# A change to a kernel

A Trainium2 kernel in Tile. Each change is traced through the code before it is run; then its result is given, and at the end why.

## The inputs

From the reference program:

~~~python
D_MODEL = 1024
BATCH = 1
SEQ = 256
DEPTH = 2
DEC_BATCH = 8
DEC_SEQ = 4
PAST_LEN = 2048
PAGE_SIZE = 128
HEAD_DIM = 64
A_WIDTH = D_MODEL // 2
N_HEADS = A_WIDTH // HEAD_DIM
DECAY_LORA = max(32, int(round(1.8 * D_MODEL ** 0.5 / 32)) * 32)
AAA_LORA = max(32, int(round(1.8 * D_MODEL ** 0.5 / 32)) * 32)
GATE_LORA = max(32, int(round(0.6 * D_MODEL ** 0.8 / 32)) * 32)
A_PROJ = 3 * A_WIDTH + DECAY_LORA + AAA_LORA + GATE_LORA
A_SPLITS = (A_WIDTH, 2 * A_WIDTH, 3 * A_WIDTH, 3 * A_WIDTH + DECAY_LORA, 3 * A_WIDTH + DECAY_LORA + AAA_LORA)
GN_EPS = 64e-5
POOL_WINDOWS = (2, 4, 8, 16)
N_POOL_GROUPS = len(POOL_WINDOWS)
B_WIDTH = D_MODEL // 2
POOL_GW = B_WIDTH // N_POOL_GROUPS
POOL_HIST = max(POOL_WINDOWS) - 1
P_TOTAL = A_PROJ + B_WIDTH
D_FF = 256 * ((8 * D_MODEL // 3 + 255) // 256)
N_SUB = 3
NORM_EPS = 1e-6
kernel_name = "rwkv7_pool_gated_hybrid_step"
_drawn_inputs = setup_inputs
def setup_inputs(seed: int = 0) -> dict:
    key = jax.random.key(seed)
    ks = iter(jax.random.split(key, 48))
    def nrm(shape, scale):
        return jax.random.normal(next(ks), shape, jnp.float32) * scale
    D = D_MODEL
    return {
        "x_prompt": nrm((BATCH, SEQ, D), 1.0),
        "x_sample": nrm((DEC_BATCH, DEC_SEQ, D), 1.0),
        "state_wkv": nrm((DEPTH, DEC_BATCH, N_HEADS, HEAD_DIM, HEAD_DIM), 0.3),
        "state_shift": nrm((DEPTH, DEC_BATCH, 1, A_PROJ), 1.0),
        "state_pool": nrm((DEPTH, DEC_BATCH, POOL_HIST, B_WIDTH), 1.0),
        "c_prompt": nrm((BATCH, D), 1.0),
        "c_sample": nrm((DEC_BATCH, D), 1.0),
        "norm_g": 1.0 + nrm((DEPTH, N_SUB, D), 0.05),
        "w_mod": nrm((DEPTH, D, 3 * N_SUB * D), 0.5 * D ** -0.5),
        "b_mod": nrm((DEPTH, 3 * N_SUB * D), 0.02),
        "w_ffn_in": nrm((DEPTH, 2, D, 2 * D_FF), D ** -0.5),
        "w_ffn_out": nrm((DEPTH, 2, D_FF, D), D_FF ** -0.5),
        "w_in": nrm((DEPTH, D, P_TOTAL), D ** -0.5),
        "mu_shift": jax.random.uniform(next(ks), (DEPTH, A_PROJ), jnp.float32),
        "w0": -1.0 + nrm((DEPTH, A_WIDTH), 1.0),
        "w2": nrm((DEPTH, DECAY_LORA, A_WIDTH), DECAY_LORA ** -0.5),
        "a0": nrm((DEPTH, A_WIDTH), 0.5),
        "a2": nrm((DEPTH, AAA_LORA, A_WIDTH), AAA_LORA ** -0.5),
        "g2": nrm((DEPTH, GATE_LORA, A_WIDTH), GATE_LORA ** -0.5),
        "k_k": 0.85 + nrm((DEPTH, A_WIDTH), 0.05),
        "k_a": 1.0 + nrm((DEPTH, A_WIDTH), 0.05),
        "r_k": nrm((DEPTH, N_HEADS, HEAD_DIM), 0.1),
        "ln_x_w": 1.0 + nrm((DEPTH, A_WIDTH), 0.05),
        "ln_x_b": nrm((DEPTH, A_WIDTH), 0.02),
        "w_pool": nrm((DEPTH, N_POOL_GROUPS, POOL_GW, POOL_GW), POOL_GW ** -0.5),
        "pool_scale": 1.0 + nrm((DEPTH, B_WIDTH), 0.1),
        "w_br_a": nrm((DEPTH, A_WIDTH, D), A_WIDTH ** -0.5),
        "w_br_b": nrm((DEPTH, B_WIDTH, D), B_WIDTH ** -0.5),
        "w_gate": nrm((DEPTH, D, 2 * D), D ** -0.5),
        "b_gate": nrm((DEPTH, 2 * D), 0.02),
        "w_out": nrm((DEPTH, D, D), D ** -0.5),
        "final_g": 1.0 + nrm((D,), 0.05),
    }
def setup_inputs(seed=0):
    import zlib
    import numpy as np
    out = dict(_drawn_inputs(seed))
    spreads = {}
    factors = {'ln_x_w': 8.0, 'ln_x_b': 21.539, 'b_gate': 8.0, 'pool_scale': 2.992}
    for name, (base, spread) in spreads.items():
        noise = np.random.default_rng([zlib.crc32(name.encode()), seed]).standard_normal(out[name].shape)
        drawn = base * np.exp(spread * noise) if base else spread * noise
        out[name] = __import__('jax').numpy.asarray(drawn.astype(out[name].dtype))
    for name, factor in factors.items():
        out[name] = (out[name] * factor).astype(out[name].dtype)
    return out
~~~

## The kernel

This version passes the check below. Parts that the changes do not touch are left out, as marked.

~~~python
import math
from contextlib import ExitStack
import numpy as np
import concourse.bass as bass
import concourse.tile as tile
from concourse import mybir
F32 = mybir.dt.float32
F32R = mybir.dt.float32r
AF = mybir.ActivationFunctionType
ALU = mybir.AluOpType
AX = mybir.AxisListType
PSUM = bass.MemoryType.PSUM
P = 128
D = 1024
KD = 8
TP = 256
NB = 8
TS = 4
NS = NB * TS
NT = TP + NS
DEPTH = 2
H = 8
HP = 4
CH = 64
NCH = TP // CH
DFF = 2816
KF = DFF // P
A_PROJ = 1824
NPA = 15
HIST = 15
WINDOWS = (2, 4, 8, 16)
PEXT = HIST + TP + NB * (HIST + TS)
SEXT = 1 + TP + NB * (TS + 1)
NC9 = 1 + NB
GN_EPS = 64e-5
NORM_EPS = 1e-6
C_DECAY = math.exp(-0.5)
IN_TILES = (
    [("la", 12)] + [("k", 4 + i) for i in range(4)] + [("r", i) for i in range(4)]
    + [("v", 8 + i) for i in range(4)] + [("gl", 13), ("gl", 14)]
    + [("pool", 15 + i) for i in range(4)]
)
SLOT = 16
STRIP = 8
def ffn_order(l, f):
    o = [("fi", l, f, m, k) for k in range(KD) for m in (0, KF, 1, KF + 1)]
    for j in range(2, KF):
        for m in (j, KF + j):
            o += [("fi", l, f, m, k) for k in range(KD)]
    o += [("fo", l, f, m, k) for m in range(KD) for k in range(KF)]
    return o
def mixer_order(l):
    o = [("in", l, 0, m, k) for k in range(KD) for m in range(4)]
    o += [("in", l, 0, m, k) for m in range(4, len(IN_TILES)) for k in range(KD)]
    for m in range(KD):
        o += [("ga", l, 0, KD + m, k) for k in range(KD)]
        o += [("bb", l, 0, m, k) for k in range(4)]
    o += [("ga", l, 0, m, k) for m in range(KD) for k in range(KD)]
    o += [("ba", l, 0, m, k) for m in range(KD) for k in range(4)]
    for h in range(2):
        o += [("wo", l, 0, m, k) for k in range(KD) for m in range(4 * h, 4 * h + 4)]
    return o
def weight_order():
    o = []
    for l in range(DEPTH):
        o += ffn_order(l, 0) + mixer_order(l) + ffn_order(l, 1)
    return o
PARAMS = [("norm_g", 24), ("b_mod", 72), ("mu", 15), ("w0", 4), ("a0", 4), ("k_k", 4), ("k_a", 4),
# ... lines 69 to 73 left out
NPAR = _o
CONSTS = [("ident", 128), ("bones", 128), ("cm", 128), ("ones", 128), ("hsel", 32), ("hb", 512),
# ... lines 76 to 81 left out
NCST = _o
def make_consts():
    c = np.zeros((P, NCST), np.float32)
    def put(name, a):
        o, w = COFF[name]
        c[: a.shape[0], o:o + w] = a.reshape(a.shape[0], w)
    p = np.arange(P)
    put("ident", np.eye(P, dtype=np.float32))
    same = (p[:, None] // 64 == p[None, :] // 64).astype(np.float32)
    put("bones", same)
    put("cm", np.eye(P, dtype=np.float32) - same / 64.0)
# ... lines 93 to 101 left out
    s, t = p % 64, np.arange(64)
    put("maskp", np.stack([s[:, None] < t, s[:, None] <= t], 1).astype(np.float32))
    s, t = p % 32, np.arange(32)
    blk = s[:, None] // TS == t // TS
    put("masks", np.stack([blk & (s[:, None] < t), blk & (s[:, None] <= t)], 1).astype(np.float32))
    put("bmask", ((p % 32)[:, None] // TS == np.arange(NB)).astype(np.float32))
    put("id32", ((p % 32)[:, None] == np.arange(32)).astype(np.float32))
    put("sel", ((p % 32)[:, None] == np.arange(NC9)).astype(np.float32))
    sc = np.ones(NT, np.float32)
    sc[0:TP:CH] = 0.0
# ... lines 112 to 115 left out
    put("eps", np.full((P, 1), NORM_EPS, np.float32))
    put("gneps", np.full((P, 1), GN_EPS, np.float32))
    return c
class Kernel:
    def __init__(self, ctx, tc, io):
        self.ctx, self.tc, self.nc, self.io = ctx, tc, tc.nc, io
        self.order = weight_order()
        self.wpos = 0
        self.nstrips = len(self.order) // STRIP
        self.raw, self.hl = {}, {}
        self.next_slot, self.next_split = 0, 0
        self.psn = 0
        self.fill = []
    def pool(self, name, bufs=1, **kw):
        return self.ctx.enter_context(self.tc.tile_pool(name=name, bufs=bufs, **kw))
    def load_slot(self):
        s = self.next_slot
        if s * SLOT >= len(self.order):
            return
        t = self.p_raw.tile([P, SLOT * P], F32, tag="raw", name=f"raw{s}")
        self.nc.sync.dma_start(out=t, in_=self.io["wflat"][s])
        self.raw[s] = t
        self.next_slot += 1
    def split_strip(self):
        j = self.next_split
        if j >= self.nstrips:
            return
        s, o = divmod(j * STRIP, SLOT)
        while self.next_slot <= s:
            self.load_slot()
        src = self.raw[s][:, o * P:(o + STRIP) * P]
        wh = self.p_hl.tile([P, STRIP * P], F32R, tag="wh", name=f"wh{j}")
        wl = self.p_hl.tile([P, STRIP * P], F32R, tag="wl", name=f"wl{j}")
        self.nc.scalar.copy(wh, src)
        self.nc.vector.tensor_tensor(out=wl, in0=src, in1=wh.bitcast(F32), op=ALU.subtract)
        self.hl[j] = (wh, wl)
        self.next_split += 1
        if o + STRIP == SLOT:
            del self.raw[s]
            self.load_slot()
    def weight(self, key):
        assert self.order[self.wpos] == key, (self.order[self.wpos], key)
        j, o = divmod(self.wpos, STRIP)
        while self.next_split <= min(j + self.AHEAD, self.nstrips - 1):
            self.split_strip()
        for x in [x for x in self.hl if x < j]:
            del self.hl[x]
        self.wpos += 1
        wh, wl = self.hl[j]
        return wh[:, o * P:(o + 1) * P], wl[:, o * P:(o + 1) * P]
    def mm3(self, ps, key, xh, xl, start, stop):
        wh, wl = self.weight(key)
        mm = self.nc.tensor.matmul
        mm(ps, wh, xh, start=start, stop=False)
        mm(ps, wh, xl, start=False, stop=False)
        mm(ps, wl, xh, start=False, stop=stop)
    def ps_mm(self):
        return self.p_mm.tile([P, 512], F32, tag="mm", name="psmm")
    def ps_wk(self):
        return self.p_wk.tile([P, 512], F32, tag="wk", name="pswk")
    def ps_any(self):
        self.psn += 1
        return self.ps_mm() if self.psn % 2 else self.ps_wk()
    def cst(self, name, rows=P):
        o, w = COFF[name]
        return self.consts[:rows, o:o + w]
    def par(self, l, name, i=None):
        o, w = POFF[name]
        if i is None:
            return self.params[l][:, o:o + w]
        return self.params[l][:, o + i:o + i + 1]
    def run_fill(self, n=1):
        for _ in range(n):
            while self.fill:
                try:
                    next(self.fill[0])
                    break
                except StopIteration:
                    self.fill.pop(0)
            else:
                return
    def drain_fill(self):
        while self.fill:
            self.run_fill()
    def load_mod(self, l, nb):
        t = []
        for h in range(2):
            m = self.p_raw.tile([P, 4, 512], F32, tag="raw", name=f"modw{l}_{nb}_{h}")
            self.nc.sync.dma_start(out=m, in_=self.io["wmod"][l, nb, h])
            t.append(m)
        return t
    def mod_rows(self, l, nb):
        nc = self.nc
        w = self.load_mod(l, nb)
        ps = self.ps_mm()
        for k in range(KD):
            q = k % 4
            nc.tensor.matmul(ps[32 * q:32 * q + 32, :], self.csilu[:, k, :], w[k // 4][:, k % 4, :],
                             start=(k < 4), stop=(k >= 4))
        rows = self.p_rows.tile([P, 512], F32, tag="rows", name="rows")
        nc.vector.tensor_copy(rows, ps)
        return rows
    def mod_cols(self, l, nb, rows):
        nc = self.nc
        ps = self.ps_mm()
        for j in range(4):
            nc.tensor.matmul(ps[:, 9 * j:9 * j + 9], rows[:, 128 * j:128 * j + 128], self.cst("sel"),
                             start=True, stop=True)
        o = POFF["b_mod"][0] + 4 * nb
        nc.vector.tensor_tensor(
            out=self.mod[l][:, 4 * nb:4 * nb + 4, :], in0=ps[:, 0:36].rearrange("p (j c) -> p j c", j=4),
            in1=self.params[l][:, o:o + 4].unsqueeze(2).to_broadcast([P, 4, NC9]), op=ALU.add)
        if nb % 2 == 0:
            return
        slot = nb // 2
        m = self.mod[l][:, 8 * slot:8 * slot + 8, :]
        if slot in (1, 4, 7):
            g = self.par(l, "norm_g")[:, 8 * (slot // 3):8 * (slot // 3) + 8]
            nc.vector.scalar_tensor_tensor(
                out=m, in0=m, scalar=1.0, in1=g.unsqueeze(2).to_broadcast([P, 8, NC9]),
                op0=ALU.add, op1=ALU.mult)
        elif slot in (2, 8):
            nc.vector.tensor_scalar(m, m, 0.5, None, op0=ALU.mult)
    def mod_stream(self, l, blocks):
        prev = None
        for nb in blocks:
            rows = self.mod_rows(l, nb)
            yield
            if prev is not None:
                self.mod_cols(l, *prev)
                yield
            prev = (nb, rows)
        self.mod_cols(l, *prev)
        yield
    def square(self, k):
        nc = self.nc
        x = self.x[:, k, :]
        if k == 0:
            self.ss = self.p_nrm.tile([P, NT], F32, tag="ss", name="ss")
            nc.gpsimd.tensor_tensor(out=self.ss, in0=x, in1=x, op=ALU.mult)
        elif k < KD - 1:
            t = self.p_nrm.tile([P, NT], F32, tag="sq", name="sq")
            nc.gpsimd.tensor_tensor(out=t, in0=x, in1=x, op=ALU.mult)
            nc.gpsimd.tensor_tensor(out=self.ss, in0=self.ss, in1=t, op=ALU.add)
        else:
            self.sq7 = self.p_nrm.tile([P, NT], F32, tag="sq7", name="sq7")
            nc.scalar.activation(out=self.sq7, in_=x, func=AF.Square)
    def rstd(self):
        nc = self.nc
        ps = self.ps_any()
        nc.tensor.matmul(ps[:, :NT], self.cst("ones"), self.ss, start=True, stop=False)
        nc.tensor.matmul(ps[:, :NT], self.cst("ones"), self.sq7, start=False, stop=True)
        r = self.p_nrm.tile([P, NT], F32, tag="rstd", name="rstd")
        nc.scalar.activation(out=r, in_=ps[:, :NT], func=AF.Sqrt, scale=1.0 / D, bias=self.cst("eps"))
        nc.vector.reciprocal(out=r, in_=r)
        return r
    def bc(self, m):
        return m[:, 1:NC9].unsqueeze(2).to_broadcast([P, NB, TS])
    def smp(self, ap):
        return ap.rearrange("p (b t) -> p b t", b=NB)
    def modnorm(self, l, sub):
        nc = self.nc
        r = self.rstd()
        uh = self.p_u.tile([P, KD, NT], F32R, tag="uh", name="uh")
        ul = self.p_u.tile([P, KD, NT], F32R, tag="ul", name="ul")
        for k in range(KD):
            sh = self.mod[l][:, 8 * (3 * sub) + k, :]
            g1 = self.mod[l][:, 8 * (3 * sub + 1) + k, :]
            t = self.p_nrm.tile([P, NT], F32, tag="xn", name="xn", bufs=2)
# ... lines 285 to 293 left out
    def split(self, src, hi, lo):
        self.nc.scalar.copy(hi, src)
        self.nc.vector.tensor_tensor(out=lo, in0=src, in1=hi.bitcast(F32), op=ALU.subtract)
    def residual(self, l, slot, m, ps):
        nc = self.nc
        x = self.x[:, m, :]
        g = self.mod[l][:, 8 * slot + m, :]
        nc.vector.scalar_tensor_tensor(out=x[:, :TP], in0=ps[:, :TP], scalar=g[:, 0:1], in1=x[:, :TP],
                                       op0=ALU.mult, op1=ALU.add)
        t = self.p_nrm.tile([P, NS], F32, tag="rs", name="rs", bufs=2)
        nc.vector.tensor_tensor(out=self.smp(t), in0=self.smp(ps[:, TP:NT]), in1=self.bc(g), op=ALU.mult)
        nc.vector.tensor_tensor(out=x[:, TP:], in0=x[:, TP:], in1=t, op=ALU.add)
        self.square(m)
    def ffn(self, l, f, nfill):
        nc = self.nc
        uh, ul = self.modnorm(l, 0 if f == 0 else 2)
        with self.tc.tile_pool(name=f"ffn{l}{f}", bufs=1) as ph:
            hh = ph.tile([P, KF, NT], F32R, tag="hh", name="hh")
            hl = ph.tile([P, KF, NT], F32R, tag="hlo", name="hl")
            def gated(j, pg, pu):
                s = ph.tile([P, NT], F32, tag="sg", name="sg", bufs=2)
                nc.scalar.activation(out=s, in_=pg[:, :NT], func=AF.Silu)
                h = ph.tile([P, NT], F32, tag="h", name="h", bufs=2)
                nc.vector.tensor_tensor(out=h, in0=s, in1=pu[:, :NT], op=ALU.mult)
                self.split(h, hh[:, j, :], hl[:, j, :])
            first = [self.ps_any() for _ in range(4)]
            for k in range(KD):
                for i, m in enumerate((0, KF, 1, KF + 1)):
                    self.mm3(first[i][:, :NT], ("fi", l, f, m, k), uh[:, k, :], ul[:, k, :], k == 0, k == KD - 1)
            gated(0, first[0], first[1])
# ... lines 324 to 332 left out
            for m in range(KD):
                ps = self.ps_any()
                for k in range(KF):
                    self.mm3(ps[:, :NT], ("fo", l, f, m, k), hh[:, k, :], hl[:, k, :], k == 0, k == KF - 1)
                self.residual(l, 2 if f == 0 else 8, m, ps)
            self.run_fill(nfill)
    def mixer(self, l):
        nc = self.nc
        tc = self.tc
        V, S, G, T = nc.vector, nc.scalar, nc.gpsimd, nc.tensor
        uh, ul = self.modnorm(l, 1)
        es = ExitStack()
        pl = es.enter_context(tc.tile_pool(name=f"mx{l}", bufs=1))
        def f4(name):
            return pl.tile([P, HP, NT], F32, tag=name, name=name)
        AR = pl.tile([P, HP, NCH, 2, CH], F32, tag="AR", name="AR")
        ARs = pl.tile([P, HP, 2, NS], F32, tag="ARs", name="ARs")
        BKs = pl.tile([P, HP, 2, NS], F32, tag="BKs", name="BKs")
        xk, xv, aa, bv, ex = f4("xk"), f4("xv"), f4("aa"), f4("bv"), f4("ex")
        sgl = pl.tile([P, 2, NT], F32, tag="sgl", name="sgl")
        gam = pl.tile([P, HP, NCH + NB], F32, tag="gam", name="gam")
        t2 = pl.tile([P, KD, NT], F32, tag="t2", name="t2")
        gA = pl.tile([P, KD, NT], F32, tag="gA", name="gA")
        shs = pl.tile([P, NPA, NB], F32, tag="shs", name="shs")
        sho = pl.tile([P, NPA, NC9], F32, tag="sho", name="sho")
        mu1 = pl.tile([P, NPA], F32, tag="mu1", name="mu1")
        ka1 = pl.tile([P, HP], F32, tag="ka1", name="ka1")
        nc.scalar.dma_start(out=shs, in_=self.io["shift"][l])
        V.tensor_scalar(mu1, self.par(l, "mu"), -1.0, 1.0, op0=ALU.mult, op1=ALU.add)
        V.tensor_scalar(ka1, self.par(l, "k_a"), -1.0, 1.0, op0=ALU.mult, op1=ALU.add)
        pe_cm = tc.tile_pool(name=f"mxe{l}", bufs=1)
        pe = pe_cm.__enter__()
        def e4(name):
            return pe.tile([P, HP, NT], F32, tag=name, name=name)
        xr, sig, cs, ep, en = e4("xr"), e4("sig"), e4("cs"), e4("ep"), e4("en")
        lora = pe.tile([P, 512], F32, tag="lora", name="lora")
        wpl = pe.tile([P, 4, P], F32, tag="wpl", name="wpl")
        nc.scalar.dma_start(out=lora, in_=self.io["lora"][l])
        nc.scalar.dma_start(out=wpl, in_=self.io["wpool"][l])
        xla = pe.tile([P, NT], F32, tag="xla", name="xla")
        th = pe.tile([64, NT], F32, tag="th", name="th")
        poolo = pe.tile([P, 4, NC9, HIST], F32, tag="poolo", name="poolo")
        def shifted(i, ps, dst):
            ext = pe.tile([P, SEXT], F32, tag="ext", name="ext", bufs=3)
# ... lines 377 to 389 left out
        def pooled(g, ps):
            w = WINDOWS[g]
            px = pe.tile([P, PEXT], F32, tag="px", name="px", bufs=2)
            pxs = px[:, HIST + TP:].rearrange("p (b t) -> p b t", b=NB)
            G.memset(px[:, 0:HIST], 0.0)
            nc.scalar.dma_start(out=poolo[:, g, 1:, :], in_=self.io["poolh"][l][:, g])
            G.tensor_copy(pxs[:, :, 0:HIST], poolo[:, g, 1:, :])
            S.copy(px[:, HIST:HIST + TP], ps[:, :TP])
            S.copy(pxs[:, :, HIST:], self.smp(ps[:, TP:NT]))
            cur, d = px, 1
            while d < w:
                nx = pe.tile([P, PEXT], F32, tag="pw", name="pw", bufs=2)
# ... lines 402 to 404 left out
            dd = pe.tile([P, NT], F32, tag="dd", name="dd", bufs=2)
# ... lines 406 to 416 left out
        def pool_out(g, dd):
            ps = self.ps_mm()
            T.matmul(ps[:, :NT], wpl[:, g, :], dd, start=True, stop=True)
            yb = pe.tile([P, NT], F32, tag="yb", name="yb", bufs=2)
            S.activation(out=yb, in_=ps[:, :NT], func=AF.Copy, scale=self.par(l, "pool_scale", g))
            self.split(yb, ybh[:, g, :], ybl[:, g, :])
        def lora_mm(which):
            for j in range(4):
                ps = self.ps_wk()
                rows = slice(0, 64) if which == "w" else slice(64, 128)
                rhs = th if which == "w" else xla[64:128, :]
                T.matmul(ps[:, :NT], lora[rows, 128 * j:128 * j + 128], rhs, start=True, stop=True)
                dst, b = (sig, "w0") if which == "w" else (aa, "a0")
                S.activation(out=dst[:, j, :], in_=ps[:, :NT], func=AF.Sigmoid, bias=self.par(l, b, j))
        dds = {}
        def project(m, ps):
            name, i = IN_TILES[m]
            if name == "la":
                shifted(i, ps, xla)
                S.activation(out=th, in_=xla[0:64, :], func=AF.Tanh)
            elif name in "krv":
                shifted(i, ps, {"k": xk, "r": xr, "v": xv}[name][:, i % 4, :])
            elif name == "gl":
                shifted(i, ps, sgl[:, i - 13, :])
                S.activation(out=sgl[:, i - 13, :], in_=sgl[:, i - 13, :], func=AF.Sigmoid)
            else:
                dds[i - 15] = pooled(i - 15, ps)
        def strip_in(m):
            ps = self.ps_mm()
            for k in range(KD):
                self.mm3(ps[:, :NT], ("in", l, 0, m, k), uh[:, k, :], ul[:, k, :], k == 0, k == KD - 1)
            project(m, ps)
        def st_decay():
            for j in range(HP):
                V.tensor_tensor_scan(out=cs[:, j, :], data0=self.cst("scan"), data1=sig[:, j, :], initial=0.0,
                                     op0=ALU.mult, op1=ALU.add)
            S.activation(out=en, in_=cs, func=AF.Exp, scale=C_DECAY)
            S.activation(out=ep, in_=cs, func=AF.Exp, scale=-C_DECAY)
            V.tensor_tensor(out=ex, in0=cs, in1=sig, op=ALU.subtract)
            S.activation(out=ex, in_=ex, func=AF.Exp, scale=-C_DECAY)
            V.tensor_copy(gam[:, :, 0:NCH], ep[:, :, CH - 1:TP:CH])
            V.tensor_copy(gam[:, :, NCH:], ep[:, :, TP + TS - 1:NT:TS])
        kk = cs
        def st_kk():
# ... lines 461 to 467 left out
            rn = pe.tile([8, NT], F32, tag="rn", name="rn")
# ... lines 469 to 475 left out
        def st_k():
            for j in range(HP):
                S.activation(out=sig[:, j, :], in_=aa[:, j, :], func=AF.Identity,
                             scale=self.par(l, "k_a", j), bias=ka1[:, j:j + 1])
            V.tensor_tensor(out=xk, in0=xk, in1=sig, op=ALU.mult)
        def st_ab():
            V.tensor_tensor(out=aa, in0=aa, in1=kk, op=ALU.mult)
            V.scalar_tensor_tensor(out=ex, in0=kk, scalar=-1.0, in1=ex, op0=ALU.mult, op1=ALU.mult)
            for j in range(HP):
                G.tensor_copy(AR[:, j, :, 0, :], ex[:, j, :TP].rearrange("p (c t) -> p c t", c=NCH))
            G.tensor_copy(ARs[:, :, 0, :], ex[:, :, TP:])
            V.tensor_tensor(out=aa, in0=aa, in1=en, op=ALU.mult)
        def st_bonus():
            for j in range(HP):
                V.scalar_tensor_tensor(out=sig[:, j, :], in0=xr[:, j, :], scalar=self.par(l, "r_k", j),
                                       in1=xk[:, j, :], op0=ALU.mult, op1=ALU.mult)
                ps = self.ps_wk()
                T.matmul(ps[:, :NT], self.cst("bones"), sig[:, j, :], start=True, stop=True)
                V.tensor_tensor(out=bv[:, j, :], in0=xv[:, j, :], in1=ps[:, :NT], op=ALU.mult)
        def st_rk():
            V.tensor_tensor(out=xk, in0=xk, in1=en, op=ALU.mult)
            for j in range(HP):
                V.tensor_tensor(out=AR[:, j, :, 1, :], in0=xr[:, j, :TP].rearrange("p (c t) -> p c t", c=NCH),
                                in1=ep[:, j, :TP].rearrange("p (c t) -> p c t", c=NCH), op=ALU.mult)
            V.tensor_tensor(out=ARs[:, :, 1, :], in0=xr[:, :, TP:], in1=ep[:, :, TP:], op=ALU.mult)
            G.tensor_copy(BKs[:, :, 0, :], aa[:, :, TP:])
            G.tensor_copy(BKs[:, :, 1, :], xk[:, :, TP:])
# ... lines 503 to 526 left out
        ybh = pe.tile([P, 4, NT], F32R, tag="en", name="ybh")
        ybl = pe.tile([P, 4, NT], F32R, tag="ep", name="ybl")
# ... lines 529 to 532 left out
        def gate_b():
            for m in range(KD):
# ... lines 535 to 539 left out
                gb = pe.tile([P, NT], F32, tag="gb", name="gb", bufs=2)
# ... lines 541 to 550 left out
        def gate_a():
            for m in range(KD):
                ps = self.ps_mm()
                for k in range(KD):
                    self.mm3(ps[:, :NT], ("ga", l, 0, m, k), uh[:, k, :], ul[:, k, :], k == 0, k == KD - 1)
                    if k == 3:
                        yield
                S.activation(out=gA[:, m, :], in_=ps[:, :NT], func=AF.Sigmoid, bias=self.par(l, "b_gate", m))
                yield
        for _ in gate_b():
# ... lines 561 to 564 left out
        pw_cm = tc.tile_pool(name=f"mxw{l}", bufs=1)
        pw = pw_cm.__enter__()
        tm = {n: pw.tile([P, 2, 512], F32, tag=f"tm{n}", name=f"tm{n}") for n in "ABKV"}
        MB = pw.tile([P, 2, 2, HP, 2, CH], F32, tag="MB", name="MB")
        MK = pw.tile([P, 2, 2, HP, 2, CH], F32, tag="MK", name="MK")
        UV = pw.tile([P, HP, 64], F32, tag="UV", name="UV")
        BKT = pw.tile([P, HP, 64], F32, tag="BKT", name="BKT")
        BKhs = pw.tile([P, HP, 2, NS], F32, tag="BKhs", name="BKhs")
        SCs = pw.tile([P, HP, 2, NS], F32, tag="SCs", name="SCs")
        AS = pw.tile([P, HP, 64], F32, tag="AS", name="AS")
        Xs = pw.tile([P, HP, 64], F32, tag="Xs", name="Xs")
        Gs = pw.tile([P, HP, NS], F32, tag="Gs", name="Gs")
        Mc = pw.tile([P, 16, 32], F32, tag="Mc", name="Mc")
        Gc = pw.tile([P, 16, 32], F32, tag="Gc", name="Gc")
        Tc = pw.tile([P, 16, 32], F32, tag="Tc", name="Tc")
# ... lines 580 to 594 left out
        ps = self.ps_wk()
# ... lines 596 to 609 left out
        def substitute():
            for s in range(31):
                n = 31 - s
                sh = pw.tile([P, 16, 32], F32, tag="sh", name="sh", bufs=2)
                V.stream_shuffle(sh[:, :, :n], Mc[:, :, s + 1:], [s] * 32)
                V.tensor_tensor(out=sh[:, :, :n], in0=sh[:, :, :n],
                                in1=Gc[:, :, s:s + 1].to_broadcast([P, 16, n]), op=ALU.mult)
                V.tensor_tensor(out=Gc[:, :, s + 1:], in0=Gc[:, :, s + 1:], in1=sh[:, :, :n], op=ALU.add)
                yield
        def substitute_s():
            g5 = Gs.rearrange("p h (b t) -> p h b t", b=NB)
            for s in range(TS - 1):
                sh = pw.tile([P, 16, 32], F32, tag="sh", name="sh", bufs=2)[:, :HP, :]
                V.stream_shuffle(sh, SCs[:, :, 0, :], [TS * (p // TS) + s for p in range(32)])
                s5 = sh.rearrange("p h (b t) -> p h b t", b=NB)
                n = TS - 1 - s
                V.tensor_tensor(out=s5[:, :, :, s + 1:], in0=s5[:, :, :, s + 1:],
                                in1=g5[:, :, :, s:s + 1].to_broadcast([P, HP, NB, n]), op=ALU.mult)
                V.tensor_tensor(out=g5[:, :, :, s + 1:], in0=g5[:, :, :, s + 1:], in1=s5[:, :, :, s + 1:], op=ALU.add)
        sub = substitute()
        def steps(n):
            for _ in range(n):
                next(sub, None)
# ... lines 633 to 658 left out
        AT, BT, KT, VT = (tm[n] for n in "ABKV")
        ps = self.ps_wk()
# ... lines 661 to 666 left out
        ps = self.ps_wk()
# ... lines 668 to 678 left out
        for hp in range(HP):
            s0 = pw.tile([P, NB, 64], F32, tag="s0", name="s0", bufs=2)
# ... lines 681 to 686 left out
            ms = pw.tile([P, NB, 64], F32, tag="ms", name="ms", bufs=2)
# ... lines 688 to 691 left out
        ps = self.ps_wk()
# ... lines 693 to 701 left out
        self.run_fill()
        ps = self.ps_wk()
        for hp in range(HP):
            for e in range(2):
# ... lines 706 to 712 left out
        Ysb = pl.tile([P, HP, NT], F32, tag="xk", name="Y")
        ps = self.ps_wk()
        for hp in range(HP):
            for e in range(2):
                r = slice(64 * e, 64 * e + 64)
                T.matmul(ps[r, 32 * hp:32 * hp + 32], UV[r, hp, :], SCs[r, hp, 1, :], start=True, stop=False)
                r2 = slice(64 * e + 32, 64 * e + 64)
                T.matmul(ps[r, 32 * hp:32 * hp + 32], AS[r2, hp, :], self.cst("ident")[r2, r2], start=False, stop=True)
        S.copy(Ysb[:, :, TP:], ps[:, 0:128].rearrange("p (h t) -> p h t", h=HP))
        for hp in range(HP):
            s0 = pw.tile([P, NB, 64], F32, tag="s0", name="s0", bufs=2)
            nc.scalar.dma_start(out=s0, in_=self.io["wkv"][l][:, hp])
            uv = pw.tile([P, NB, 64], F32, tag="ms", name="ms", bufs=2)
            G.tensor_tensor(out=uv, in0=UV[:, hp, :].unsqueeze(1).to_broadcast([P, NB, 64]), in1=bm, op=ALU.mult)
            G.tensor_tensor(out=s0, in0=s0, in1=gam[:, hp, NCH:].unsqueeze(2).to_broadcast([P, NB, 64]), op=ALU.mult)
            ps = self.ps_wk()
            for e in range(2):
                r = slice(64 * e, 64 * e + 64)
                T.matmul(ps[r, :], BKT[r, hp, :], uv[r].rearrange("p b v -> p (b v)"), start=True, stop=True)
            V.tensor_tensor(out=s0, in0=s0, in1=ps.rearrange("p (b v) -> p b v", b=NB), op=ALU.add)
            nc.sync.dma_start(out=self.io["o_wkvs"][l][:, hp], in_=s0)
            steps(2)
            self.run_fill()
        for i in range(2):
            ps = self.ps_wk()
            for h in range(H):
                hp, e = divmod(h, 2)
# ... lines 740 to 750 left out
        O1 = pw.tile([P, 16, 32], F32, tag="sh", name="O1", bufs=2)
        ps = self.ps_wk()
        for i in range(2):
            for e in range(2):
# ... lines 755 to 765 left out
        for q in range(2):
            r, r2 = slice(64 * q, 64 * q + 32), slice(64 * q + 32, 64 * q + 64)
            G.tensor_copy(G64[r, :, :, :, 0, 0:32].rearrange("p i e h t -> p (i e h) t"), Gc[r])
            G.tensor_copy(G64[r2, :, :, :, 0, 32:64].rearrange("p i e h t -> p (i e h) t"), Gc[r2])
        ps = self.ps_wk()
        for u in range(16):
            for q in range(2):
# ... lines 773 to 779 left out
        WT = pl.tile([P, 2, HP, 2, CH], F32, tag="aa", name="WT")
        for q in range(2):
            ps = self.ps_wk()
            r = slice(64 * q, 64 * q + 64)
            for hp in range(HP):
# ... lines 785 to 790 left out
        UT = pl.tile([P, 2, 512], F32, tag="ex", name="UT")
        Sbd = {c: pw.tile([P, HP, 128], F32, tag=("Mc", "Tc", "Gc")[c - 1], name=f"S{c}") for c in range(1, NCH)}
        Sfin = pw.tile([P, HP, 64], F32, tag="Sf", name="Sf")
        for c in range(1, NCH):
            G.memset(Sbd[c], 0.0)
        for c in range(NCH):
            i, q = divmod(c, 2)
            r = slice(64 * q, 64 * q + 64)
            if q == 0:
                ups = self.ps_wk()
                for h in range(H):
                    hp, e = divmod(h, 2)
                    for qq in range(2):
                        rr = slice(64 * qq, 64 * qq + 64)
                        T.matmul(ups[rr, 64 * h:64 * h + 64], G64[rr, i, e, hp, 0, :], X1[rr, i, e, hp, 0, :],
                                 start=(h == 0), stop=(c + qq == 0 and h == H - 1))
            pps = self.ps_wk()
            for h in range(H):
                hp, e = divmod(h, 2)
                T.matmul(pps[64 * e:64 * e + 64, 64 * hp:64 * hp + 64], KT[r, i, 64 * h:64 * h + 64],
                         VT[r, i, 64 * h:64 * h + 64], start=(hp == 0), stop=False)
            if c:
                for hp in range(HP):
                    T.matmul(ups[r, 128 * hp:128 * hp + 128], WT[:, q, hp, i, :], Sbd[c][:, hp, :],
                             start=False, stop=(hp == HP - 1))
                sg = pw.tile([P, HP, 64], F32, tag="Sg", name="Sg")
                for e in range(2):
# ... lines 818 to 823 left out
            for h in range(H):
                hp, e = divmod(h, 2)
                T.matmul(pps[64 * e:64 * e + 64, 64 * hp:64 * hp + 64], BT[r, i, 64 * h:64 * h + 64],
                         UT[r, i, 64 * h:64 * h + 64], start=False, stop=(hp == HP - 1))
            p3 = pps[:, 0:256].rearrange("p (h v) -> p h v", h=HP)
            for e in range(2):
                re = slice(64 * e, 64 * e + 64)
                dst = Sbd[c + 1][re, :, 64 * e:64 * e + 64] if c + 1 < NCH else Sfin[re]
                if c:
                    V.tensor_tensor(out=dst, in0=sg[re], in1=p3[re], op=ALU.add)
                else:
                    V.tensor_copy(dst, p3[re])
            self.run_fill()
        nc.sync.dma_start(out=self.io["o_wkvp"][l], in_=Sfin)
        Yv = Ysb[:, :, :TP].rearrange("p h (i q t) -> p h i q t", i=2, q=2)
        for q in range(2):
            ps = self.ps_wk()
            r = slice(64 * q, 64 * q + 64)
            n = 0
            for i in range(2):
                c = 2 * i + q
                for hp in range(HP):
                    o = 128 * hp + 64 * i
                    for e in range(2):
                        h = 2 * hp + e
                        d = ps[64 * e:64 * e + 64, o:o + 64]
                        T.matmul(d, VT[r, i, 64 * h:64 * h + 64], MK[r, i, e, hp, 1, :],
                                 start=(n == 0), stop=False)
                        T.matmul(d, UT[r, i, 64 * h:64 * h + 64], MB[r, i, e, hp, 1, :],
                                 start=False, stop=(i == 1 and hp == HP - 1 and c == 0))
                    n += 1
            for i in range(2):
                c = 2 * i + q
                if c:
                    for hp in range(HP):
                        o = 128 * hp + 64 * i
                        T.matmul(ps[:, o:o + 64], Sbd[c][:, hp, :], AR[:, hp, c, 1, :],
                                 start=False, stop=(i == 1 and hp == HP - 1))
            S.copy(Yv[:, :, :, q, :], ps.rearrange("p (h i t) -> p h i t", h=HP, i=2))
            self.run_fill()
        pw_cm.__exit__(None, None, None)
        pt_cm = tc.tile_pool(name=f"mxt{l}", bufs=1)
        pt = pt_cm.__enter__()
        g2a = pt.tile([P, 512], F32, tag="g2a", name="g2a")
        g2b = pt.tile([32, 512], F32, tag="g2b", name="g2b")
        nc.scalar.dma_start(out=g2a, in_=self.io["g2a"][l])
        nc.scalar.dma_start(out=g2b, in_=self.io["g2b"][l])
        yw = pt.tile([P, HP, NT], F32, tag="yw", name="yw")
        sq = pt.tile([P, HP, NT], F32, tag="ysq", name="ysq")
        for j in range(HP):
            ps = self.ps_wk()
            T.matmul(ps[:, :NT], self.cst("cm"), Ysb[:, j, :], start=True, stop=True)
            S.activation(out=sq[:, j, :], in_=ps[:, :NT], func=AF.Square)
            V.tensor_scalar(yw[:, j, :], ps[:, :NT], self.par(l, "ln_w", j), None, op0=ALU.mult)
        self.run_fill()
        ps = self.ps_wk()
        for j in range(HP):
            T.matmul(ps[:8, :NT], self.cst("hsel")[:, 8 * j:8 * j + 8], sq[:, j, :], start=(j == 0), stop=(j == HP - 1))
        rn = pt.tile([8, NT], F32, tag="yrn", name="yrn")
# ... lines 883 to 887 left out
        yah = pt.tile([P, HP, NT], F32R, tag="yah", name="yah")
        yal = pt.tile([P, HP, NT], F32R, tag="yal", name="yal")
        for j in range(HP):
            ps = self.ps_wk()
            T.matmul(ps[:, :NT], self.cst("hb", 8)[:, 128 * j:128 * j + 128], rn, start=True, stop=True)
            pg = self.ps_wk()
            T.matmul(pg[:, :NT], g2a[:, 128 * j:128 * j + 128], sgl[:, 0, :], start=True, stop=False)
            T.matmul(pg[:, :NT], g2b[:, 128 * j:128 * j + 128], sgl[0:32, 1, :], start=False, stop=True)
            V.tensor_tensor(out=yw[:, j, :], in0=yw[:, j, :], in1=ps[:, :NT], op=ALU.mult)
            V.scalar_tensor_tensor(out=yw[:, j, :], in0=yw[:, j, :], scalar=self.par(l, "ln_b", j), in1=bv[:, j, :],
                                   op0=ALU.add, op1=ALU.add)
            V.tensor_tensor(out=yw[:, j, :], in0=yw[:, j, :], in1=pg[:, :NT], op=ALU.mult)
            self.split(yw[:, j, :], yah[:, j, :], yal[:, j, :])
        mh = self.p_u.tile([P, KD, NT], F32R, tag="uh", name="mh")
        ml = self.p_u.tile([P, KD, NT], F32R, tag="ul", name="ml")
        for m in range(KD):
            ps = self.ps_mm()
            for k in range(4):
                self.mm3(ps[:, :NT], ("ba", l, 0, m, k), yah[:, k, :], yal[:, k, :], k == 0, k == 3)
            V.tensor_tensor(out=gA[:, m, :], in0=gA[:, m, :], in1=ps[:, :NT], op=ALU.mult)
            V.tensor_tensor(out=gA[:, m, :], in0=gA[:, m, :], in1=t2[:, m, :], op=ALU.add)
            self.split(gA[:, m, :], mh[:, m, :], ml[:, m, :])
        for hf in range(2):
            pss = [self.ps_mm() if hf == 0 else self.ps_wk() for _ in range(4)]
            for k in range(KD):
                for i in range(4):
                    self.mm3(pss[i][:, :NT], ("wo", l, 0, 4 * hf + i, k), mh[:, k, :], ml[:, k, :], k == 0, k == KD - 1)
            for i in range(4):
                self.residual(l, 5, 4 * hf + i, pss[i])
        pt_cm.__exit__(None, None, None)
        es.close()
    def run(self):
        nc, io = self.nc, self.io
        self.AHEAD = 1
        p_c = self.pool("const")
        self.p_raw = self.pool("raw", bufs=3)
        self.p_hl = self.pool("hl", bufs=2)
        self.p_rows = self.pool("rows", bufs=2)
        self.p_nrm = self.pool("nrm", bufs=1)
        self.p_u = self.pool("u", bufs=1)
        self.p_mm = self.pool("psmm", bufs=4, space=PSUM)
        self.p_wk = self.pool("pswk", bufs=4, space=PSUM)
        self.consts = p_c.tile([P, NCST], F32, name="consts")
        nc.scalar.dma_start(out=self.consts, in_=io["consts"])
        cc = p_c.tile([P, KD, NC9], F32, name="cc")
        nc.scalar.dma_start(out=cc, in_=io["c"])
        self.x = p_c.tile([P, KD, NT], F32, name="x")
        nc.scalar.dma_start(out=self.x, in_=io["x"])
        self.params, self.mod = [], []
        for l in range(DEPTH):
            t = p_c.tile([P, NPAR], F32, name=f"par{l}")
            nc.scalar.dma_start(out=t, in_=io["params"][l])
            self.params.append(t)
            self.mod.append(p_c.tile([P, 72, NC9], F32, name=f"mod{l}"))
        fg = p_c.tile([P, KD], F32, name="fg")
        nc.scalar.dma_start(out=fg, in_=io["final_g"])
        self.csilu = p_c.tile([P, KD, 32], F32, name="csilu")
        nc.vector.memset(self.csilu, 0.0)
        nc.scalar.activation(out=self.csilu[:, :, :NC9], in_=cc, func=AF.Silu)
        for k in range(KD):
            self.square(k)
        for _ in self.mod_stream(0, range(0, 4)):
            pass
        for _ in self.mod_stream(0, range(4, 18)):
            pass
        for l in range(DEPTH):
            if l + 1 < DEPTH:
                self.fill = [self.mod_stream(l + 1, range(0, 18))]
            self.ffn(l, 0, 6)
            self.mixer(l)
            self.drain_fill()
            self.ffn(l, 1, 6)
        r = self.rstd()
        yo = self.p_u.tile([P, KD, NT], F32, tag="uh", name="yo")
        for k in range(KD):
            nc.vector.tensor_tensor(out=yo[:, k, :], in0=self.x[:, k, :], in1=r, op=ALU.mult)
            nc.vector.tensor_scalar(yo[:, k, :], yo[:, k, :], fg[:, k:k + 1], None, op0=ALU.mult)
            if k % 4 == 3:
                nc.sync.dma_start(out=io["o_y"][:, k - 3:k + 1], in_=yo[:, k - 3:k + 1, :])
        assert self.wpos == len(self.order)
def colmajor(a, n):
    b = np.zeros(n * P, np.float32)
    b[: a.size] = a.ravel()
    return b.reshape(n, P).T
def pack(inp):
    d = {k: np.asarray(v) for k, v in inp.items()}
    f = np.float32
    o = {}
    x = np.concatenate([d["x_prompt"].reshape(TP, D), d["x_sample"].reshape(NS, D)], 0)
    o["x"] = x.T.reshape(KD, P, NT).transpose(1, 0, 2)
    c = np.concatenate([d["c_prompt"], d["c_sample"]], 0)
    o["c"] = c.T.reshape(KD, P, NC9).transpose(1, 0, 2)
    o["consts"] = make_consts()
    win = np.zeros((DEPTH, D, 19 * P), f)
    win[:, :, :A_PROJ] = d["w_in"][:, :, :A_PROJ]
    win[:, :, NPA * P:] = d["w_in"][:, :, A_PROJ:]
    src = {"fi": lambda l, f_: d["w_ffn_in"][l, f_], "fo": lambda l, f_: d["w_ffn_out"][l, f_],
           "in": lambda l, f_: win[l], "ga": lambda l, f_: d["w_gate"][l],
           "ba": lambda l, f_: d["w_br_a"][l], "bb": lambda l, f_: d["w_br_b"][l],
           "wo": lambda l, f_: d["w_out"][l]}
    order = weight_order()
    wf = np.empty((len(order) // SLOT, P, SLOT, P), f)
    for n, (name, l, f_, m, k) in enumerate(order):
        if name == "in":
            m = IN_TILES[m][1]
        wf[n // SLOT, :, n % SLOT] = src[name](l, f_)[k * P:(k + 1) * P, m * P:(m + 1) * P]
    o["wflat"] = wf.reshape(len(order) // SLOT, P, SLOT * P)
    wm = d["w_mod"].reshape(DEPTH, 2, 4, P, 18, 512)
    o["wmod"] = wm.transpose(0, 4, 1, 3, 2, 5)
    par = np.zeros((DEPTH, P, NPAR), f)
    names = {"norm_g": "norm_g", "b_mod": "b_mod", "mu": "mu_shift", "w0": "w0", "a0": "a0", "k_k": "k_k", "k_a": "k_a",
             "r_k": "r_k", "ln_w": "ln_x_w", "ln_b": "ln_x_b", "pool_scale": "pool_scale", "b_gate": "b_gate"}
    for l in range(DEPTH):
        for n, (off, w) in POFF.items():
            par[l, :, off:off + w] = colmajor(d[names[n]][l], w)
    o["params"] = par
    o["final_g"] = colmajor(d["final_g"], KD)
    o["lora"] = np.concatenate([d["w2"], d["a2"]], 1)
    o["g2a"] = d["g2"][:, :P]
    o["g2b"] = d["g2"][:, P:]
    o["wpool"] = d["w_pool"].transpose(0, 2, 1, 3)
    sh = np.zeros((DEPTH, NB, NPA * P), f)
    sh[:, :, :A_PROJ] = d["state_shift"][:, :, 0]
    o["shift"] = sh.reshape(DEPTH, NB, NPA, P).transpose(0, 3, 2, 1)
    ph = d["state_pool"].reshape(DEPTH, NB, HIST, 4, P)
    o["poolh"] = ph.transpose(0, 4, 3, 1, 2)
    st = d["state_wkv"].reshape(DEPTH, NB, HP, 2, 64, 64)
    o["wkv"] = st.transpose(0, 3, 5, 2, 1, 4).reshape(DEPTH, P, HP, NB, 64)
    return {k: np.ascontiguousarray(v) for k, v in o.items()}
OUTS = {"o_y": (P, KD, NT), "o_wkvp": (DEPTH, P, HP, 64), "o_wkvs": (DEPTH, P, HP, NB, 64),
        "o_shift": (DEPTH, P, NPA, NC9), "o_pool": (DEPTH, P, 4, NC9, HIST)}
def unpack(r):
    y = r["o_y"].transpose(1, 0, 2).reshape(D, NT).T
    yp = np.ascontiguousarray(y[:TP]).reshape(1, TP, D)
    ys = np.ascontiguousarray(y[TP:]).reshape(NB, TS, D)
    wp = r["o_wkvp"].reshape(DEPTH, 2, 64, HP, 64).transpose(0, 3, 1, 4, 2).reshape(DEPTH, 1, H, 64, 64)
    ws = r["o_wkvs"].reshape(DEPTH, 2, 64, HP, NB, 64).transpose(0, 4, 3, 1, 5, 2).reshape(DEPTH, NB, H, 64, 64)
    sh = r["o_shift"].transpose(0, 3, 2, 1).reshape(DEPTH, NC9, NPA * P)[:, :, :A_PROJ]
    po = r["o_pool"].transpose(0, 3, 4, 2, 1).reshape(DEPTH, NC9, HIST, 4 * P)
    return (yp, ys, np.ascontiguousarray(wp), np.ascontiguousarray(sh[:, 0:1])[:, :, None, :],
            np.ascontiguousarray(po[:, 0:1]), np.ascontiguousarray(ws),
            np.ascontiguousarray(sh[:, 1:])[:, :, None, :], np.ascontiguousarray(po[:, 1:]))
def kernel(**inputs):
    import concourse.bacc as bacc
    from concourse.bass_utils import run_bass_kernel_spmd
    arrays = pack(inputs)
    nc = bacc.Bacc("TRN2", target_bir_lowering=False, num_devices=1)
    io = {}
    for name, a in arrays.items():
        io[name] = nc.dram_tensor(f"in_{name}", a.shape, F32, kind="ExternalInput").ap()
    for name, shape in OUTS.items():
        io[name] = nc.dram_tensor(name, shape, F32, kind="ExternalOutput").ap()
    with tile.TileContext(nc) as tc, ExitStack() as ctx:
        with tc.manual_schedule():
            Kernel(ctx, tc, io).run()
    r = run_bass_kernel_spmd(nc, [{f"in_{k}": v for k, v in arrays.items()}], core_ids=[0])
    return unpack(r.results[0])
~~~

## The check

Each version is built for the chip and then run in the instruction-level simulator with its race detector on. The run must end, and the outputs must be finite and agree with the reference within bounds. A version can fail by a data race, a semaphore race, a deadlock, NaN or inf, wrong values, a read of memory that it has not written, or a refusal by the build. The simulator fills memory that was never written with NaN and refuses most reads of bytes that still belong to an earlier tile. Tile gives a tile its slot at its first write; tiles of one tag take their slots in the order in which the code first writes them, while other ready work may be reordered; a deadlock over slots is found when the kernel is built.

## Change 1, to the kernel above

~~~diff
--- before.py
+++ after.py
@@ -40,8 +40,8 @@
     + [("v", 8 + i) for i in range(4)] + [("gl", 13), ("gl", 14)]
     + [("pool", 15 + i) for i in range(4)]
 )
-SLOT = 16
-STRIP = 8
+SLOT = 8
+STRIP = 4
 def ffn_order(l, f):
     o = [("fi", l, f, m, k) for k in range(KD) for m in (0, KF, 1, KF + 1)]
     for j in range(2, KF):
@@ -199,9 +199,9 @@
             self.run_fill()
     def load_mod(self, l, nb):
         t = []
-        for h in range(2):
-            m = self.p_raw.tile([P, 4, 512], F32, tag="raw", name=f"modw{l}_{nb}_{h}")
-            self.nc.sync.dma_start(out=m, in_=self.io["wmod"][l, nb, h])
+        for h in range(4):
+            m = self.p_mw.tile([P, 2, 512], F32, tag="modw", name=f"modw{l}_{nb}_{h}")
+            self.nc.sync.dma_start(out=m, in_=self.io["wmod"][l, nb, :, 2 * h:2 * h + 2])
             t.append(m)
         return t
     def mod_rows(self, l, nb):
@@ -210,7 +210,7 @@
         ps = self.ps_mm()
         for k in range(KD):
             q = k % 4
-            nc.tensor.matmul(ps[32 * q:32 * q + 32, :], self.csilu[:, k, :], w[k // 4][:, k % 4, :],
+            nc.tensor.matmul(ps[32 * q:32 * q + 32, :], self.csilu[:, k, :], w[k // 2][:, k % 2, :],
                              start=(k < 4), stop=(k >= 4))
         rows = self.p_rows.tile([P, 512], F32, tag="rows", name="rows")
         nc.vector.tensor_copy(rows, ps)
@@ -918,11 +918,12 @@
         es.close()
     def run(self):
         nc, io = self.nc, self.io
-        self.AHEAD = 1
+        self.AHEAD = 0
         p_c = self.pool("const")
-        self.p_raw = self.pool("raw", bufs=3)
-        self.p_hl = self.pool("hl", bufs=2)
-        self.p_rows = self.pool("rows", bufs=2)
+        self.p_raw = self.pool("raw", bufs=4)
+        self.p_mw = self.pool("modw", bufs=2)
+        self.p_hl = self.pool("hl", bufs=4)
+        self.p_rows = self.pool("rows", bufs=1)
         self.p_nrm = self.pool("nrm", bufs=1)
         self.p_u = self.pool("u", bufs=1)
         self.p_mm = self.pool("psmm", bufs=4, space=PSUM)
@@ -992,8 +993,8 @@
             m = IN_TILES[m][1]
         wf[n // SLOT, :, n % SLOT] = src[name](l, f_)[k * P:(k + 1) * P, m * P:(m + 1) * P]
     o["wflat"] = wf.reshape(len(order) // SLOT, P, SLOT * P)
-    wm = d["w_mod"].reshape(DEPTH, 2, 4, P, 18, 512)
-    o["wmod"] = wm.transpose(0, 4, 1, 3, 2, 5)
+    wm = d["w_mod"].reshape(DEPTH, KD, P, 18, 512)
+    o["wmod"] = wm.transpose(0, 3, 2, 1, 4)
     par = np.zeros((DEPTH, P, NPAR), f)
     names = {"norm_g": "norm_g", "b_mod": "b_mod", "mu": "mu_shift", "w0": "w0", "a0": "a0", "k_k": "k_k", "k_a": "k_a",
              "r_k": "r_k", "ln_w": "ln_x_w", "ln_b": "ln_x_b", "pool_scale": "pool_scale", "b_gate": "b_gate"}
@@ -1038,7 +1039,6 @@
     for name, shape in OUTS.items():
         io[name] = nc.dram_tensor(name, shape, F32, kind="ExternalOutput").ap()
     with tile.TileContext(nc) as tc, ExitStack() as ctx:
-        with tc.manual_schedule():
-            Kernel(ctx, tc, io).run()
+        Kernel(ctx, tc, io).run()
     r = run_bass_kernel_spmd(nc, [{f"in_{k}": v for k, v in arrays.items()}], core_ids=[0])
     return unpack(r.results[0])
~~~

### Trace

1. The diff, in order.
 - `SLOT = 8`, `STRIP = 4`: raw tiles shrink to [128, 1024] fp32 (4 KiB) and wh/wl to [128, 512] (2 KiB). `wflat` gets twice as many slots.
 - `load_mod`: four [P, 2, 512] tiles, tag "modw" in the new pool `p_mw`, instead of two in "raw". The DRAM index changes.
 - `mod_rows`: operand index `w[k // 2][:, k % 2, :]`.
 - `run`: AHEAD 0, raw bufs 4, modw bufs 2, hl bufs 4, rows bufs 1.
 - `pack`: new wmod layout.
 - `kernel`: `tc.manual_schedule()` is removed.

2. Does the weight stream still divide? One ffn is 2·22·8 + 8·22 = 528. A mixer is 152 + 96 + 64 + 32 + 64 = 408. A layer is 1464 and the whole is 2928. That gives 366 slots of 8 and 732 strips of 4, both whole.
 - Strip 0: `divmod(0, 8)` gives s=0, o=0; slot 0 is loaded and columns 0..511 are split.
 - Strip 1: o=4, o+STRIP=8=SLOT, so raw 0 is dropped and slot 1 is loaded.
 - Middle, strip 366: s=366·4//8=183, o=0.
 - Last, strip 731: s=365, o=4; then `load_slot` returns since 366·8 ≥ 2928.
 With AHEAD 0, `weight` splits strip j when `next_split <= j`, before `self.hl[j]` is read. No missing key.

3. Is the modulation data right? `reshape(DEPTH, KD, P, 18, 512)` puts row k·128+p at [k, p], and `transpose(0, 3, 2, 1, 4)` gives [l, nb, p, k, 512]. The slice `[l, nb, :, 2 * h:2 * h + 2]` is [128, 2, 512] and holds k=2h and 2h+1. k=0 reads w[0][:,0], k=3 reads w[1][:,1], k=7 reads w[3][:,1]. The values match.

4. Space. Raw goes from 24 to 16 KiB, modw adds 8, hl stays at 16, rows goes from 4 to 2. The sum drops by 2 KiB, so growth is not a concern.

5. Do four modw tiles over two slots stall? The DMA of h=2 needs the slot of h=0, released by matmuls k=0 and k=1, which come later in the code. Those matmuls need only h=0, csilu and the psum tile, whose predecessors in tag "mm" do not depend on h=2. Ready matmuls may go ahead of the blocked DMA. Then h=3 follows k=2 and k=3. k=4..7 add into quadrants started by k=0..3. No cycle arises here.

6. Does `rows` with one slot stall? `mod_stream` runs `rows = self.mod_rows(l, nb)`, yields, and only then `self.mod_cols(l, *prev)`. So `nc.vector.tensor_copy(rows, ps)` for nb is rows(nb)'s first write and needs rows(nb−1) released. The last readers of rows(nb−1) are the four matmuls of `mod_cols`, later in the code. Until then the psum tile of `mod_rows(nb)` holds one of four "mm" slots.
 In the prologue: rows0, rows1, cols0, rows2, cols1. The cols0 tile is the next "mm" tile, three slots are open, its matmuls read the finished rows0, and the copy of rows1 then runs. This part closes.

7. What if other work comes between? For l=0 the stream is `self.fill`. Step 1 is rows0, step 2n is rows n, step 2n+1 is cols n−1, step 36 is cols17. `self.ffn(l, 0, 6)` ends with `run_fill(6)`: rows0, rows1, cols0, rows2, cols1, rows3. (Part of ffn is left out; another fill there would change the count.) The mixer then begins with rows3 in psum, its copy waiting for cols2, which comes at the next fill.
 Tag "mm" is first written in code order, so the tile of cols2 must wait for all "mm" tiles of the mixer before it. Single tiles from `strip_in` pass through the other three slots. A group of four "mm" tiles live together would not: the fourth gets no slot, the first three cannot finish past the strips they share with it, and the held slot needs cols2, queued behind the fourth.

8. Where do four live at once?
 - The order `for k in range(KD) for m in range(4)` makes the first four "in" projections run together. Whether their psum tiles come from `ps_mm` or `ps_any` lies in left-out lines. With `ps_any` only two are "mm".
 - `pss = [self.ps_mm() if hf == 0 else self.ps_wk() for _ in range(4)]` plainly takes four "mm" tiles, with k outside i. Strip j holds one k for all four i, so k=0 cannot complete without the fourth tile. If the stream stands at an even step 2..34 there, the slot of `mod_rows` is held and the next cols comes only in `drain_fill`, after the group. That is a closed cycle.

9. What is the parity at `wo`? The printed fills are 6 in ffn, then 1 after the AS part, 4 in the hp loop, 4 in the c loop, 2 in the q loop and 1 before `hsel`: 18, an even number. Left-out lines around `gate_b` and the substitution may hold more, which may change the parity or exhaust all 36. The printed count alone ends in the blocked state.
 With bufs=2 the copy of rows(nb) would have had its own slot, so the psum tile would have been freed at once; the reduction creates the hazard.

10. Does freer order break PSUM groups? The pair `UV ... start=True` and `AS ... start=False` repeats in one bank. The Trainium skill states that a start clears the bits of the whole bank on the written quadrants. If several starts of one quadrant ran before their AS partners, the partial sums would be overwritten. Both operands are produced earlier, in partly unseen lines, and matmuls into one bank of one tile keep code order. So this does not happen here.

11. Data races under automatic scheduling: Tile generates the semaphores from tile accesses, and no access here bypasses a tile. The new operands are fp32 SBUF tiles into matmul, which is legal.

12. Weighing. The weight re-slicing, wmod layout and modw pool close. The riskiest item is `rows` with one slot against the staggered `mod_stream`: a held "mm" bank meets a group of four "mm" tiles, and the printed fill count is even at both places. Unseen fills could shift it, so the forecast is not certain. The likeliest first failure is a slot cycle found at build time. A pass would rest on an odd or exhausted stream at `pss` and on `ps_any` at the first projections.

Verdict before the run: it deadlocks (chance of passing: 42 in 100).

### Result

The version deadlocked.

~~~text
DeadlockException: Deadlock detected!
Tile ext_3490 (needed by I-3491, InstMemset from kernel.py::378) is waiting for a slot of tag 'ext' (without tag= or offset=, a tile's tag is its name) of pool 'mxe0' (bufs=3); all of that tag's slots are held by ext_3459, ext_3470, ext_3480.
Tile px_4240 (needed by I-4241, InstMemset from kernel.py::394) is waiting for a slot of tag 'px' (without tag= or offset=, a tile's tag is its name) of pool 'mxe0' (bufs=2); all of that tag's slots are held by px_4132, px_4182.
Tile wh136_3391 (needed by I-3393, InstTensorCopy from kernel.py::149) is waiting for a slot of tag 'wh' of pool 'hl' (bufs=4); all of that tag's slots are held by wh132_3323, wh133_3339, wh134_3357, wh135_3373.
Tile raw72_3578 (needed by I-3579, InstDMACopy from kernel.py::136) is waiting for a slot of tag 'raw' of pool 'raw' (bufs=4); all of that tag's slots are held by raw68_3377, raw69_3411, raw70_3445, raw71_3521.
Tile psmm_3322 (needed by I-3336, InstMatmult from kernel.py::169) is waiting for a slot of tag 'mm' of pool 'psmm' (bufs=4); all of that tag's slots are held by psmm_3206, psmm_3319, psmm_3320, psmm_3321.
Tile rows_3215 (needed by I-3216, InstTensorCopy from kernel.py::216) is waiting for a slot of tag 'rows' (without tag= or offset=, a tile's tag is its name) of pool 'rows' (bufs=1); all of that tag's slots are held by rows_3190.
Tile modw1_4_2_5494 (needed by I-5495, InstDMACopy from kernel.py::204) is waiting for a slot of tag 'modw' of pool 'modw' (bufs=2); all of that tag's slots are held by modw1_4_0_5490, modw1_4_1_5492.
If the tiles on a line above must be live at the same time, raise bufs= for their tag or give some of them another tag.
  line 1041, in kernel: with tile.TileContext(nc) as tc, ExitStack() as ctx:
~~~

## Trying a fix

Steps 6 to 8 found it. `rows_3215` waits for `rows_3190`, which needs cols2, so `psmm_3206` keeps one "mm" slot. `psmm_3319` to `psmm_3321` take the others and `psmm_3322` gets none: strip 132 opens the first projections. `bufs=1` is at fault; a second rows slot frees the bank.

~~~diff
--- before.py
+++ after.py
@@ -924,5 +924,5 @@
         self.p_mw = self.pool("modw", bufs=2)
         self.p_hl = self.pool("hl", bufs=4)
-        self.p_rows = self.pool("rows", bufs=1)
+        self.p_rows = self.pool("rows", bufs=2)
         self.p_nrm = self.pool("nrm", bufs=1)
         self.p_u = self.pool("u", bufs=1)
~~~

Before rows n is made, `mod_stream` has issued cols n−2, so two slots always let the copy run and free its "mm" bank, at the first projections and at `pss`. The four pools raw, modw, hl and rows then total 16+8+16+4 = 44 KiB, as before the change. The modw DMAs still wait for matmuls later in the code, which is acyclic. Chance of passing: 77 in 100.

The patched version passed the check.

The pass confirms that a second rows slot is enough for the check; the patched version was not run on a chip. The patch cures the fault and adds no order. It gives up the one-slot rows pool, and with it the 2 KiB saved in step 4. That the waiting copy needed cols2 rests on the left-out `ffn` lines holding no fill. The pass shows no wrong sums.

## Why change 1 failed

Here the producer is traced again before the last reader of its previous tile. With one slot, the new tile's copy waits, and the PSUM bank it would empty stays taken until that reader runs. That closes wherever the reader can still get its own bank, as in the prologue of step 6. A reader whose own bank stands behind a group needing every slot of the tag, one of which the waiting copy keeps, never runs. This comes from the stated slot rule: one tag's tiles are first written in code order. In the passing kernel `bufs=2` protected these lines.

On a chip. The build stops while the instructions are being ordered, so no program exists and nothing reaches a chip.

The trace in hindsight. Steps 6 to 8 decided it, and they hold. Recounted: 2928 weights, 366 slots, 732 strips, 18 printed fills.

Step 7's guess that just the six printed fills precede the mixer fits the order of the ids but is not proved by them. Step 8 left the first projections open, their psum lines being left out; the message settles it, since all four of their tiles are "mm". Step 9 rested on `pss` at `wo`, a later place that the failing build did not need to reach; its parity stays unsettled, and with two rows slots it no longer matters.

The modw wait of step 5 appeared behind the blocked bank, and the patched version passed with modw still at two slots. The patch leaves the lines of step 10's UV and AS pair alone.

To carry over. When a pool drops to one slot, check whether its producer is traced again before the old tile's last reader, and whether the producer's PSUM bank shares a tag with a later group that needs every slot of that tag.
